# A change to a kernel

A Trainium2 kernel in raw Bass. Each change is traced through the code before it is run; then its result is given, and at the end why.

## The inputs

From the reference program:

~~~python
D_MODEL = 1024
BATCH = 1
SEQ = 256
DEPTH = 2
HEAD_DIM = 64
NA_HEADS = 8
DIFF_HEADS = 4
GQA_Q_HEADS = 8
GQA_KV_HEADS = 2
BRANCH_WIDTH = 512
N_BRANCHES = 3
D_FF = 2816
GRID_W = 64
NA_WIN_ROWS = 8
NA_WIN_COLS = 16
WINDOW = 128
BLOCK = 128
T5_BUCKETS = 32
T5_MAX_DIST = 128
T5_HEADS = DIFF_HEADS + GQA_Q_HEADS
NEG_INF = -1e30
EPS = 1e-6
PROJ_SPLITS = (
    NA_HEADS * HEAD_DIM, NA_HEADS * HEAD_DIM, NA_HEADS * HEAD_DIM,
    DIFF_HEADS * 2 * HEAD_DIM, DIFF_HEADS * 2 * HEAD_DIM, DIFF_HEADS * 2 * HEAD_DIM,
    GQA_Q_HEADS * HEAD_DIM, GQA_KV_HEADS * HEAD_DIM, GQA_KV_HEADS * HEAD_DIM,
)
W_IN_COLS = sum(PROJ_SPLITS)
PROJ_OFFSETS = tuple(sum(PROJ_SPLITS[:i + 1]) for i in range(len(PROJ_SPLITS) - 1))
DEPTH_2 = 1
CTX_LEN = 256
ATTN_HEADS = 8
ATTN_KV_HEADS = 2
GQA_GROUP = ATTN_HEADS // ATTN_KV_HEADS
RET_HEADS = 4
RET_QK_DIM = 64
RET_V_DIM = 128
ATTN_WIDTH = ATTN_HEADS * HEAD_DIM
RET_WIDTH = RET_HEADS * RET_V_DIM
PROJ_DIM = sum(PROJ_SIZES)
def setup_inputs(seed=0):
    out = dict(first_inputs(seed))
    for name, value in second_inputs(seed + 1).items():
        if name != "x":
            out[name + "_2"] = value
    return out
def setup_inputs(seed=0):
    import zlib
    import numpy as np
    out = dict(_drawn_inputs(seed))
    spreads = {}
    factors = {'b_gate': 8.0,
     'na_rpb': 3.671,
     'diff_subln_g': 3.543,
     'gqa_sink': 8.0,
     'b_ada_2': 5.007,
     'norm1_g_2': 3.627,
     'attn_q_norm_2': 8.0,
     'attn_k_norm_2': 8.0,
     'ret_gn_g_2': 5.542,
     'ret_gn_b_2': 8.0,
     'norm2_g_2': 3.077,
     'moe_b_grp_2': 8.0,
     'moe_b_exp_2': 7.673}
    for name, (base, spread) in spreads.items():
        noise = np.random.default_rng([zlib.crc32(name.encode()), seed]).standard_normal(out[name].shape)
        drawn = base * np.exp(spread * noise) if base else spread * noise
        out[name] = jnp.asarray(drawn.astype(out[name].dtype))
    for name, factor in factors.items():
        out[name] = (out[name] * factor).astype(out[name].dtype)
    return out
~~~

## The kernel

This version passes the check below. Parts that the changes do not touch are left out, as marked.

~~~python
import math
from contextlib import ExitStack
import numpy as np
import concourse.bass as bass
from concourse import mybir
ALU = mybir.AluOpType
ACT = mybir.ActivationFunctionType
F32 = mybir.dt.float32
FR = mybir.dt.float32r
U32 = mybir.dt.uint32
I32 = mybir.dt.int32
AX = mybir.AxisListType
P = 128
T = 256
TT = T // P
D = 1024
KD = D // P
DEPTH = 2
# ... lines 19 to 29 left out
SLOTS = 64
# ... lines 31 to 37 left out
RAW = 6
PAIRS = 4
PIECE = 1024
# ... lines 41 to 43 left out
CONST = {}
# ... lines 45 to 53 left out
VEC = {}
# ... lines 55 to 60 left out
def constants():
    c = np.zeros((P, CONST_N + 3 * P), np.float32)
    def put(name, a):
        at, n = CONST[name]
# ... lines 65 to 122 left out
LATE_BLOCK, LATE_TURNS = 1, 2
STORE_AT, REPEAT_AT, T5_AT, NA_AT = 20, (36, 42), 50, 56
NA_SHIFTS = 64
# ... lines 126 to 133 stand in the diff
    return j if 0 <= j < 24 and s != NORM_SPREAD else None
def turned_head(s):
# ... lines 136 to 153 left out
def stream_plan():
    plan = []
    def add(kind, key, c):
        plan.extend([(kind, key, c, 0), (kind, key, c, 1)])
    def ffn(key):
        for b in range(FF_BLOCKS + 1):
            if b < FF_BLOCKS:
                add("ffn_gate", key, b)
                add("ffn_up", key, b)
            if b:
                add("ffn_down", key, b - 1)
    for l in range(DEPTH):
        ffn((l, 0))
        for c in range(15):
            add("w_in", l, c)
        for s in range(MIX_STEPS):
            if s < 24:
                plan.append(("w_gate", l, s // 2, s % 2))
            j = merged_tile(s)
            if j is not None and j % 2 == 0:
                plan.append(("w_branch", l, j // 2, 0))
        for c in range(4):
            add("w_o", l, c)
        ffn((l, 1))
    for c in sorted(CHUNK_FIRST, key=CHUNK_FIRST.get):
        add("w_in2", 0, c)
    plan.extend(("w_out2", 0, c, half) for half in range(2) for c in OUT_ORDER[half])
    for pair in range(BLOCKS // 2):
# ... lines 182 to 188 stand in the diff
    def __call__(self, sem, n=1):
        self.seen[id(sem)] = self.seen.get(id(sem), 0) + n
# ... lines 191 to 199 left out
def build(nc, I, out):
    ctx = ExitStack()
    with ctx:
# ... lines 203 to 206 left out
        ps = ctx.enter_context(nc.psum_tensor("ps", [P, 8, 512], F32))
        with nc.sbuf_tensor("ring_over", [P, RING_OVER, LONG], F32) as ring_over:
            pass
        W = sb("W", [P, RAW, PIECE])
        WH = sb("WH", [P, PAIRS, PIECE], FR)
        WL = sb("WL", [P, PAIRS, PIECE], FR)
# ... lines 213 to 218 left out
        ones = sb("ones", [P, P])
        vec = sb("vec", [P, 256])
        eps = sb("eps", [P, 1])
# ... lines 222 to 230 left out
        subg = sb("subg", [P, 2])
# ... lines 232 to 261 left out
        def zone(*wanted):
            with ExitStack() as place_of:
                return [place_of.enter_context(nc.sbuf_tensor(*w)) for w in wanted]
        V, QK, yT, gT, Z, T5, S, PT, hh = zone(
# ... lines 266 to 268 left out
        _, ada_a, ada_b = zone(("V_only", [P, TT * 1152], F32), ("ada_a", [P, 2, PIECE], F32),
                               ("ada_b", [P, 2, PIECE], F32))
        ada_w = (ada_a, ada_b)
        mix_h = zone(("mix_h", [P, KD, T], FR))[0]
        mix_l = zone(("up_to_mix_l", [P, TT * 1152 + 22 * T], F32), ("mix_l", [P, KD, T], FR))[1]
        hid_h, hid_l = zone(("hid_h", [P, 2, 2 * T], FR), ("hid_l", [P, 2, 2 * T], FR))
        hT = zone(("gap", [P, ZONE // 4], F32), ("hT", [P, KD, T], F32))[1]
        h2h, h2l, XT, turned_place, Sel, Sel_a, SelW, SelW_a, SelT, sgE, hidE, hidT, yS, \
            place, slot, blocks, scan, first, ring_zone = zone(
            ("h2h", [P, TT, D], FR), ("h2l", [P, TT, D], FR), ("XT", [P, KD, QUAD * SLOTS], F32),
            ("turned_place", [P, LONG], F32),
            ("Sel", [P, TT, 2 * P], FR), ("Sel_a", [P, TT, 2 * P], F32), ("SelW", [P, 2, TT, P], F32),
# ... lines 281 to 292 left out
        lamrow = flat(T5[:, :, :])[:, 512:1024]
        lamprod = flat(T5[:, :, :])[:, 1024:1280]
        t5row = flat(T5[:, :, :])[0:12, 0:512]
# ... lines 296 to 301 stand in the diff
        Dm = gT[:, :, :].rearrange("p (h k) t -> p h k t", h=4)
        VR = flat(T5[:, :, :])[:, 0:2048].rearrange("p (a n) -> p a n", a=4)
        VA = flat(V[:, :, :])[:, 0:512].rearrange("p (a n) -> p a n", a=4)
# ... lines 305 to 308 left out
        def by_part(a, j):
            at = (j % 2) * 64
            return a[:, j // 2, :].rearrange("p (k m) -> p k m", k=KD)[:, :, at:at + 64]
        def const(name, rows=P):
            at, n = CONST[name]
            return C[0:rows, at:at + n]
        def col(name, k=0):
            return vec[:, VEC[name][0] + k:VEC[name][0] + k + 1]
        def cols(name):
            at, n = VEC[name]
            return vec[:, at:at + n]
# ... lines 320 to 322 left out
        na_scr = nc.dram_tensor("na_scr", (DEPTH * NA_H * NA_ROWS, P), F32, kind="Internal").ap()
        t5_scr = nc.dram_tensor("t5_scr", (12, 512), F32, kind="Internal").ap()
        na_rep = nc.dram_tensor("na_rep", (DEPTH * NA_H, NA_SHIFTS, NA_ROW), F32, kind="Internal").ap()
# ... lines 326 to 342 left out
        high_ready = ev("high_ready")
        low_ready = ev("low_ready")
        pair_used = ev("pair_used")
# ... lines 346 to 371 left out
        pv_free = ev("head_outputs_copied")
        merge_ready = ev("branch_product_ready")
# ... lines 374 to 376 left out
        dn_factor = ev("head_factors_ready")
        dn_spread = ev("head_factors_spread")
        gate_ready = ev("tanh_ready")
        yn_ready = ev("diff_norm_ready")
# ... lines 381 to 439 left out
        ada_summed = ev("ada_summed")
        plan = stream_plan()
# ... lines 442 to 447 stand in the diff
        def piece_place(i):
            if i < moe_at:
                return W[:, i % RAW, :], raw_loaded[i % RAW], 16 * (i // RAW + 1)
# ... lines 451 to 458 left out
        def may_split(n, used, free=0, ahead=PAIRS - 1):
            if n >= len(split_at):
                return False
            return n < used + free or (n < used + ahead and split_at[n] - RAW < split_at[max(used - 3, 0)])
        def split_place(n):
            return WH[:, n % PAIRS, :], WL[:, n % PAIRS, :], n - PAIRS
        block = ctx.enter_context(nc.Block())
        def piece_source(kind, key, c, half):
            if kind == "ffn_down":
                w = I["ffn_w_down"][key[0], key[1]]
                at = (2 * c + half) * P
                return w[at:at + P, :].rearrange("(k p) n -> p k n", p=P)
            if kind == "w_branch":
                return I["w_branch"][key, c // 4].rearrange("(k p) n -> p k n", p=P)[:, :, (c % 4) * 256:(c % 4 + 1) * 256]
            if kind in ("ffn_gate", "ffn_up"):
# ... lines 474 to 485 left out
        def _(sp):
# ... lines 487 to 506 left out
            def load_ada(u):
                if ada_earlier(u) is not None and ada_earlier(u) < SUMMED_FROM:
                    sp.wait_ge(ada_used, ada_earlier(u) + 1)
                if ada_earlier(u) is not None and ada_earlier(u) >= SUMMED_FROM:
                    sp.wait_ge(ada_summed, ada_earlier(u) - SUMMED_FROM + 1)
                for l in range(DEPTH):
# ... lines 513 to 518 stand in the diff
                                 w[:, 4 * half:4 * half + 4, u * 256:(u + 1) * 256])\
                        .then_inc(ada_loaded[ada_buffer(u)], 16)
            def first_experts(pieces):
                for n in pieces:
                    if n == RING_RAW:
                        sp.wait_ge(pair_used, len(split_at))
# ... lines 525 to 534 left out
                    if n < RING_RAW:
                        last = max(moe_at - RAW + (slot - moe_at) % RAW for slot in (2 * n, 2 * n + 1))
                        sp.wait_ge(plain_used, plain_no[last] + 1)
                    kind, e, c, half = plan[moe_at + n]
                    src = piece_source(kind, e, c, half)
                    tile, loaded, _ = piece_place(moe_at + n)
                    sp.dma_start(tile.rearrange("p (k n) -> p k n", k=src.shape[1]), src).then_inc(loaded, 16)
            def stream(first, last):
                expert = {}
                for i in range(first, last):
# ... lines 545 to 557 left out
                    if back >= 0:
                        if back in split_no:
                            sp.wait_ge(low_ready, split_no[back] + 1)
# ... lines 561 to 565 left out
                    tile, loaded, _ = piece_place(i)
                    sp.dma_start(tile.rearrange("p (k n) -> p k n", k=src.shape[1]), src).then_inc(loaded, 16)
                    if plan[i] == ("w_in2", 0, CHUNK[ORDER[0]], 0):
                        sp.dma_start(moe_const[:, :], I["consts"][:, CONST_MOE:]).then_inc(moe_load, 16)
                        sp.wait_ge(m_ready, KD * DEPTH)
# ... lines 571 to 577 left out
            def store_bias_rows():
                sp.wait_ge(pad_load, 16)
                sp.dma_start(na_scr, padt[0:DEPTH * NA_H * NA_ROWS, :]).then_inc(scr, 16)
# ... lines 581 to 628 left out
        def _(pe):
            due = Due()
            turns = Turns()
            st = {"taken": 0, "pairs": 0, "ada": 0, "plain": 0}
            def mm(o, lhsT, rhs, start, stop, then=None, **kw):
                ins = nc.tensor.matmul(o, lhsT, rhs, start=start, stop=stop, skip_group_check=True, **kw)
                if then is not None:
                    ins.then_inc(then, 1)
                elif st["pairs"]:
                    ins.then_inc(pair_used, st["pairs"])
                    st["pairs"] = 0
                elif st["ada"]:
                    ins.then_inc(ada_used, st["ada"])
                    st["ada"] = 0
                elif st["plain"]:
                    ins.then_inc(plain_used, st["plain"])
                    st["plain"] = 0
                return ins
# ... lines 647 to 649 left out
            def mm3(o, stat, mov, start, stop, then=None):
                mm(o, stat[0], mov[0], start, False)
                mm(o, stat[0], mov[1], False, False)
                mm(o, stat[1], mov[0], False, stop, then=then)
# ... lines 654 to 659 left out
            def take(kind):
# ... lines 661 to 663 left out
                if i in split_no:
                    n = split_no[i]
                    pe.wait_ge(low_ready, n + 1)
# ... lines 667 to 670 left out
            def done_pair(n=1):
                st["pairs"] += n
            def done_plain(n=1):
                st["plain"] += n
            def at(w, a, n=P):
                return w[0][:, a:a + n], w[1][:, a:a + n]
# ... lines 677 to 704 left out
            def squares_by_strip():
                for k in range(KD):
                    if k % 2 == 0:
                        pe.wait_ge(sq_ready, due(sq_ready))
                    at = k % 4 * 32
# ... lines 710 to 756 left out
            def ffn(l, i):
                for b in range(FF_BLOCKS + 1):
                    if b < FF_BLOCKS:
                        two_tiles("ffn_gate", begin(), h_wait=b == 0, then=work_ready)
# ... lines 761 to 763 left out
                        two_tiles("ffn_up", begin(), then=work_ready)
# ... lines 765 to 820 left out
            for l in range(DEPTH):
                ffn(l, 0)
                proj = {}
                for c in range(15):
                    bank = begin()
                    if c not in (4, 5, 10, 11, 14):
                        two_tiles("w_in", bank, h_wait=c == 0, then=work_ready)
# ... lines 828 to 848 left out
                chunk = {}
                def scores(s):
                    branch = s // 8
# ... lines 852 to 854 left out
                    for q in range(TT):
                        for e in range(2):
                            i = s % 8 + e
                            if branch == 0:
                                qt_, kt_ = i // 2, 4 + i // 2
                            elif branch == 1:
# ... lines 861 to 863 left out
                            mm(ps[:, QK_BANK + e, q * T:(q + 1) * T], QK[e * 64:e * 64 + 64, qt_, q * P:(q + 1) * P],
                               QK[e * 64:e * 64 + 64, kt_, :], True, True, then=qk_first if q else None)
                def head_values(u):
                    branch, i = u // 8, u % 8
                    if i <= 1:
                        dve_did(proj[{0: 5, 1: 11, 2: 14}[branch]])
                    pe.wait_ge(pt_ready, 20 * l + (u + 1 if branch == 0 else 8 + i // 2 + 1 if branch == 1 else u - 3))
                    pe.wait_ge(pv_free, 12 * l + u // 2)
                    if u + 2 == NORM_SUMS + 1:
                        pe.wait_ge(dn_root, l + 1)
                    for k in range(2):
                        if branch == 1:
                            mm(ps[:, PV_BANK, 0:T], V[:, k, 512 + (i // 2) * P:512 + (i // 2 + 1) * P],
                               PT[:, 1, k * T:(k + 1) * T], k == 0, k == 1, then=pv_ready if k else None)
                            continue
                        for e in range(2):
                            vc = (i - 1 + e) * 64 if branch == 0 else 1024 + (i // 4) * 64
                            mm(ps[e * 64:e * 64 + 64, PV_BANK, 0:T], V[:, k, vc:vc + 64], PT[:, e, k * T:(k + 1) * T],
                               k == 0, k == 1, then=pv_ready if k and e else None)
                for s in range(MIX_STEPS):
                    if s < 24:
                        if s % 2 == 0:
                            scores(s)
                        i = s % 8
                        m = l * 12 + s // 2
                        if i % 2 == 0 and s >= 4:
                            pe.wait_ge(gate_scaled, m - 1)
                        w = take("w_gate")
                        for f in range(2):
                            for j in range(4):
                                last = i % 2 == 1 and j == 3
                                mm3(ps[:, m % 2, f * T:(f + 1) * T], at(w, j * 256 + f * P),
                                    h_at(4 * (i % 2) + j), i % 2 + f + j == 0, last,
                                    then=gate_done if f and last else None)
                        done_pair()
                    j = merged_tile(s)
                    if j is not None:
                        branch, i = j // 8, j % 8
                        if i == 0:
                            if branch == 1:
                                pe.wait_ge(yn_ready, due(yn_ready, 4))
                            else:
                                pe.wait_ge(pv_free, 12 * l + 4 * (branch + 1))
                        if i % 2 == 0:
                            chunk["b"] = take("w_branch")
                        if j == 0:
                            pe.wait_ge(work_free, turns.n)
# ... lines 911 to 921 stand in the diff
                    if 0 <= u < 24:
                        pe.wait_ge(p_ready, due(p_ready))
                    if turned_head(s) is not None:
# ... lines 925 to 933 left out
                    if s == NORM_SUMS:
                        pe.wait_ge(sq_ready, due(sq_ready))
                        for h in range(4):
                            mm(ps[h * 32:h * 32 + 32, PV_BANK, 0:T], ones[:, 0:32], QK[:, h, :], True, True,
                               then=dn_sums if h == 3 else None)
                    if s == NORM_SPREAD:
                        pe.wait_ge(dn_factor, l + 1)
                        pe.wait_ge(pv_free, 12 * l + 9)
# ... lines 942 to 948 stand in the diff
                    for half in range(2):
                        w = take("w_o")
                        for f in range(2):
                            for j in range(4):
# ... lines 953 to 955 left out
                                mm3(ps[:, c, f * T:(f + 1) * T], at(w, j * 256 + f * P),
                                    (mix_h[:, k, :], mix_l[:, k, :]), half + f + j == 0, k == KD - 1,
                                    then=acc_ready if f and k == KD - 1 else None)
                        done_pair()
# ... lines 960 to 962 left out
            def product(ws, bank, g, half):
# ... lines 964 to 966 left out
                for j in range(4):
# ... lines 968 to 972 left out
                    for f in rows:
                        mm3(bank[:, f * T:(f + 1) * T], at(w, j * 256 + f * P), (src[0][:, k, :], src[1][:, k, :]),
# ... lines 975 to 1003 left out
            held = {}
# ... lines 1005 to 1031 left out
            for s in range(19):
                if s < 16:
# ... lines 1034 to 1038 left out
                    if s >= 2:
                        pe.wait_ge(exps, 24 * DEPTH + s - 1)
# ... lines 1041 to 1097 left out
            def logits_and_squares(b):
# ... lines 1099 to 1102 left out
                for k in (2 * b, 2 * b + 1):
                    at = k % 2 * 64
# ... lines 1105 to 1107 left out
                for k in (2 * b, 2 * b + 1):
                    at = k % 4 * 32
                    mm(squares[at:at + 32, 0:T], ones[:, 0:32], mT[:, k, :], k < 4, k >= 4,
                       then=sum_ready if k == KD - 1 else None)
            for half in range(2):
                if half == 0:
                    dve_did(pv_idx[15])
                    pe.wait_ge(exps, 24 * DEPTH + 16)
                for c in OUT_ORDER[half]:
# ... lines 1117 to 1122 left out
                    for f in range(2):
                        if half == 0 and c == OUT_ORDER[0][3] and f == 1:
                            group_factors(root)
                        for j in range(4):
                            k = 4 * half + j
                            if half and c == OUT_ORDER[1][0] and f == 0:
                                pe.wait_ge(m_ready, KD * DEPTH + j + 1)
# ... lines 1130 to 1198 left out
            def hidden_product(kind, pair, x_idx=None):
                bank = begin()
                for j in range(2):
                    w = [take(kind) for e in range(2)]
                    for i in range(4):
                        k = 4 * j + i
                        for e in range(2):
                            if x_idx is not None and k % 2 + e == 0:
                                dve_did(x_idx - 3 + k // 2)
                            at = (pair % 2 * 2 + e) * SLOTS
# ... lines 1209 to 1219 left out
            def down_product():
# ... lines 1221 to 1224 left out
                for j in range(2):
                    w = [take("moe_down") for e in range(2)]
                    for c in (2 * j, 2 * j + 1):
                        for half in range(2):
                            at = (c % 2) * D + half * 512
# ... lines 1230 to 1271 left out
        def _(act):
            due = Due()
            turns = Turns()
            st = {"split": 0, "used": 0}
# ... lines 1276 to 1278 left out
            def halves(free=0, ahead=PAIRS - 1):
                while may_split(st["split"], st["used"], free, ahead):
                    n = st["split"]
                    i = split_at[n]
                    act.wait_ge(raw_loaded[i % RAW], 16 * (i // RAW + 1))
                    high, _, before = split_place(n)
                    if before >= 0:
                        act.wait_ge(pair_used, before + 1)
                    nc.scalar.activation(high, W[:, i % RAW, :], ACT.Copy).then_inc(high_ready, 1)
                    st["split"] += 1
            def used(n, ahead=PAIRS - 1):
                st["used"] += n
                halves(ahead=ahead)
# ... lines 1292 to 1314 left out
            def split_to(n):
                while st["split"] < n:
                    i = split_at[st["split"]]
                    act.wait_ge(raw_loaded[i % RAW], 16 * (i // RAW + 1))
                    high, _, before = split_place(st["split"])
                    act.wait_ge(pair_used, before + 1)
                    nc.scalar.activation(high, W[:, i % RAW, :], ACT.Copy).then_inc(high_ready, 1)
# ... lines 1322 to 1357 left out
            def set_up():
# ... lines 1359 to 1362 left out
                nc.scalar.activation(lf[:, :], dect[:, :], ACT.Ln, bias=1.0).then_inc(act_setup, 1)
# ... lines 1364 to 1395 left out
            def rows(tile, at, n, src):
                act.dma_start(vrow[at:at + n, tile, :], src).then_inc(loads, 16)
# ... lines 1398 to 1412 left out
            for l in range(DEPTH):
# ... lines 1414 to 1416 left out
                for c in range(15):
                    used(2)
                    act.wait_ge(work_ready, turns.n + 1)
                    turns.step()
                    if c == 0:
                        strips_out()
# ... lines 1423 to 1431 stand in the diff
                            for q in range(TT):
                                nc.scalar.activation(es[:, b, q:q + 1], sink[:, l * 8 + h:l * 8 + h + 1], ACT.Exp,
                                                     bias=nm[:, b, q:q + 1])
                        for q in range(TT):
                            ins = nc.scalar.activation(S[:, b, q * T:(q + 1) * T], S[:, b, q * T:(q + 1) * T], ACT.Exp,
                                                       bias=nm[:, b, q:q + 1], accum_out=sm[:, b, q:q + 1])
                        ins.then_inc(exps, 1)
                        if s % 2 == 1:
                            act.wait_ge(gate_scaled, due(gate_scaled))
                            for f in range(2):
                                t = s - 1 + f
                                g = gT[:, (t // 8 % 2) * 8 + t % 8, :]
                                ins = nc.scalar.activation(g, g, ACT.Tanh, bias=bgh[:, l * 24 + t:l * 24 + t + 1],
                                                           scale=0.5)
                            ins.then_inc(gate_ready, 1)
                    if s == NORM_SUMS:
                        act.wait_ge(pv_free, 12 * l + 8)
                        nc.scalar.activation(QK[:, 0:4, :], yT[:, 4:8, :], ACT.Square).then_inc(sq_ready, 1)
                    if turned_head(s) is not None:
                        act.wait_ge(turned, due(turned))
                        nc.scalar.activation(PT[:, turned_head(s) % 2, :], ps[:, TURN_BANK, :], ACT.Copy)\
# ... lines 1453 to 1467 stand in the diff
            split_to(in2_at + 4)
            def evac_wait(n):
# ... lines 1470 to 1475 left out
            def side(kind, piece):
                if kind == "ss":
                    n = 512 if piece in (0, 1) else 256
                    bank = look()
                    nc.scalar.activation(PT[:, piece % 2, 0:n], bank[:, 0:n], ACT.Sqrt, bias=eps[:, :],
                                                 scale=1.0 / HD).then_inc(rms, 1)
                turns.step()
            def decay(h):
# ... lines 1484 to 1486 left out
                nc.scalar.activation(ctxd, dist, ACT.Exp, bias=lf256[:, h:h + 1], scale=lf[:, h:h + 1])
                nc.scalar.activation(tmpD.rearrange("p (a t) -> p a t", a=2), dist, ACT.Exp,
                                     bias=lf256[:, 4 + h:5 + h], scale=dect[:, 4 + h:5 + h])
# ... lines 1490 to 1529 left out
            nc.scalar.activation(S[:, 0, 0:T], bank[:, 0:T], ACT.Sqrt, bias=eps[:, :], scale=1.0 / P).then_inc(rms, 1)
# ... lines 1531 to 1583 left out
            nc.scalar.activation(rstd_of[:, :], rstd_of[:, :], ACT.Sqrt, bias=eps[:, :], scale=1.0 / D)\
# ... lines 1585 to 1591 left out
        def _(dve):
            due = Due()
            turns = Turns()
            st = {"split": 0, "used": 0}
# ... lines 1596 to 1604 left out
            def link(ins):
                ins.then_inc(order, 1)
                dve.wait_ge(order, due(order))
            def rests(free=0, ahead=PAIRS - 1):
# ... lines 1609 to 1614 stand in the diff
                    st["split"] += 1
            def used(n, ahead=PAIRS - 1):
                st["used"] += n
                rests(ahead=ahead)
            def low(k, gain):
                dve.wait_ge(norm_h, due(norm_h))
                v.scalar_tensor_tensor(out=hl[:, k, :], in0=xT[:, k, :], scalar=gain(k), in1=hh[:, k, :].bitcast(F32),
                                       op0=ALU.mult, op1=ALU.subtract).then_inc(h_ready, 1)
# ... lines 1623 to 1627 left out
            def update_and_split(scale, gain):
                update(0, scale)
                update(1, scale)
                low(0, gain)
                low(1, gain)
                update(2, scale)
                low(2, gain)
                low(3, gain)
                update(3, scale)
                for k in range(4, KD):
                    low(k, gain)
# ... lines 1639 to 1651 left out
            def norm_factor():
                dve.wait_ge(rms, due(rms))
                v.reciprocal(rstd[:, :], rs[:, :]).then_inc(rstd_ready, 1)
# ... lines 1655 to 1659 left out
            def split_to(n):
                while st["split"] < n:
                    i = split_at[st["split"]]
                    dve.wait_ge(high_ready, st["split"] + 1)
                    high, low, _ = split_place(st["split"])
                    v.tensor_tensor(low, W[:, i % RAW, :], high.bitcast(F32), ALU.subtract).then_inc(low_ready, 1)
# ... lines 1666 to 1679 left out
            def modulate_context():
                gains()
                for b in range(5):
# ... lines 1683 to 1689 left out
                    if b:
                        dve.wait_ge(ctx_high, b)
                        v.tensor_tensor(hc_l[:, 2 * b - 2:2 * b, :], cT[:, 2 * b - 2:2 * b, :],
                                        hc_h[:, 2 * b - 2:2 * b, :].bitcast(F32), ALU.subtract).then_inc(ctx_low, 1)
# ... lines 1694 to 1696 left out
                v.tensor_copy(rt[:, 1, 0:1], eps[:, :]).then_inc(lrow_ready, 1)
# ... lines 1698 to 1756 left out
            def ada_columns(u):
# ... lines 1758 to 1761 left out
                bias = cols("b_ada")[:, 2 * u:2 * u + 2].rearrange("p (a n) -> p a n", n=1).to_broadcast([P, 2, 2])
                give(v.tensor_tensor(MOD[:, 2 * u:2 * u + 2, :], bank[:, 0:4].rearrange("p (a n) -> p a n", n=2),
                                     bias, ALU.add))
            def late_vectors():
# ... lines 1766 to 1777 left out
                v.tensor_copy(rt[:, 1, 0:1], eps[:, :]).then_inc(t5r, 1)
# ... lines 1779 to 1804 left out
            def ffn(l, i):
                for b in range(FF_BLOCKS):
# ... lines 1807 to 1822 left out
                    v.tensor_tensor(hid_l[:, b % 2, :], hid_f[:, b % 2, :], hid_h[:, b % 2, :].bitcast(F32),
                                    ALU.subtract).then_inc(hid_ready, 1)
# ... lines 1825 to 1847 left out
            v.memset(ones[:, :], 1.0).then_inc(setup, 1)
            link(v.memset(padt, 0.0))
            v.memset(eps_sq[:, :], EPS * EPS)
            v.memset(eps[:, :], EPS).then_inc(pad_ready, 1)
# ... lines 1852 to 1857 left out
            for b in range(4):
# ... lines 1859 to 1861 left out
                v.tensor_copy(rt[:, 0, b:b + 1], eps[:, :]).then_inc(x_tiles, 1)
# ... lines 1863 to 1866 left out
            for l in range(DEPTH):
# ... lines 1868 to 1871 left out
                for c in range(15):
# ... lines 1873 to 1883 left out
                    if c in (4, 5, 10, 11):
                        at = (c - 4) * 256 if c < 6 else 512 + (c - 10) * 256
# ... lines 1886 to 1889 left out
                    elif c == 14:
                        v.tensor_tensor(QK[:, 20, :], bank[:, 0:T], rstd[:, :], ALU.mult)
                        v.tensor_tensor(QK[0:64, 21, :], bank[64:128, 0:T], rstd[0:64, :], ALU.mult)
                        v.tensor_tensor(QK[64:128, 21, :], bank[0:64, 0:T], rstd[64:128, :], ALU.mult)
# ... lines 1894 to 1897 left out
                    else:
                        tile = {0: 0, 1: 2, 2: 4, 3: 6, 6: 8, 7: 10, 8: 12, 9: 14, 12: 16, 13: 18}[c]
                        scale = HD ** -0.5 if c in (0, 1, 6, 7, 12, 13) else 1.0
                        give(v.scalar_tensor_tensor(out=QK[:, tile:tile + 2, :], in0=by_two(bank), scalar=scale,
                                                    in1=factor_by_two(), op0=ALU.mult, op1=ALU.mult))
                for s in range(MIX_STEPS):
                    if s < 24:
                        branch, i, b = s // 8, s % 8, s % 4
                        dve.wait_ge(qk_first, due(qk_first))
                        bank = ps[:, QK_BANK + s % 2, :]
                        table_b = Z[:, i, :] if branch == 0 else T5[:, i // 2 if branch == 1 else 4 + i, :]
# ... lines 1909 to 1912 left out
                        link(v.tensor_reduce(mx[:, b, :], S[:, b, :].rearrange("p (a n) -> p a n", a=2), AX.X, ALU.max))
                        if branch == 2:
                            v.tensor_scalar(nm[:, b, :], mx[:, b, :], sink[:, l * 8 + i:l * 8 + i + 1], -1.0,
# ... lines 1916 to 1923 stand in the diff
                        bank = ps[:, MERGE_BANK + j % 2, :]
                        g = gT[:, (branch % 2) * 8 + i, :]
                        if branch == 0:
                            v.tensor_tensor(mT[:, i, :], bank[:, 0:T], g, ALU.mult).then_inc(merge_free, 1)
                            dve.wait_ge(merge_free, due(merge_free))
                        else:
# ... lines 1930 to 1932 left out
                            if branch == 2:
# ... lines 1934 to 1936 left out
                                    mixed_low(i - 1)
                            else:
                                link(ins)
# ... lines 1940 to 1955 stand in the diff
                            dve.wait_ge(gate_done, due(gate_done))
                            v.tensor_tensor(gT[:, (branch % 2) * 8 + i - 1:(branch % 2) * 8 + i + 1, :],
# ... lines 1958 to 1960 left out
                        if branch == 2:
                            link(v.tensor_tensor(sm[:, b, :], sm[:, b, :], es[:, b, :], ALU.add))
                        link(v.reciprocal(rc[:, b, :], sm[:, b, :]))
                        if branch == 1 and i % 2 == 1:
                            link(v.tensor_scalar(rc[:, b, :], rc[:, b, :], neglam[:, l:l + 1], None, ALU.mult))
                        for q in range(TT):
                            part = S[:, b, q * T:(q + 1) * T]
                            if branch == 1 and i % 2 == 1:
# ... lines 1969 to 1974 left out
                        if branch == 1 and i % 2 == 0:
                            dve.wait_ge(p_ready, l * 24 + s + 1)
                        if s % 2 == 1:
# ... lines 1978 to 1987 stand in the diff
                    update_and_split(0.5, lambda k: col("norm_g", (l + 1) * 24 + k))
                else:
# ... lines 1990 to 1993 left out
            def both(dst, swapped, src):
                v.tensor_copy(QK[0:64, swapped, :], src[64:128])
                return v.tensor_copy(QK[64:128, swapped, :], src[0:64])
            def side(kind, piece):
                n = 512 if piece in (0, 1, 4, 5) else 256
                r = raw[:, piece, 0:n]
                if kind == "ss":
# ... lines 2001 to 2003 left out
                    give(v.reciprocal(rr, rr))
                    given()
                    gain = qg[:, :] if piece < 2 else col("k_gain")
                    dst = QK[:, 4, :] if piece == 3 else r
                    ins = v.scalar_tensor_tensor(out=dst, in0=r, scalar=gain, in1=rr, op0=ALU.mult, op1=ALU.mult)
                    if piece == 3:
                        link(ins)
                        both(4, 6, QK[:, 4, :])
# ... lines 2012 to 2036 left out
            for p, g in enumerate(ORDER):
# ... lines 2038 to 2048 left out
                elif g <= 10:
                    a = 2 if g in (7, 9) else 0
                    at = 0 if g in (7, 8) else 256
# ... lines 2052 to 2068 left out
            for s in range(19):
                if s < 16:
# ... lines 2071 to 2078 left out
                    v.tensor_copy(rt[:, 2, 0:1], eps[:, :]).then_inc(ret_a, 1)
                    if -1 <= s - RESIDUAL_AT - 1 < KD:
                        normed_residual(s - RESIDUAL_AT - 1)
                if 0 <= s - 1 < 16:
                    b = (s - 1) % 4
                    dve.wait_ge(exps, due(exps))
                    v.reciprocal(rc[:, b, 0:1], sm[:, b, 0:1]).then_inc(rc_ready, 1)
# ... lines 2086 to 2111 left out
            for h in range(4):
                v.scalar_tensor_tensor(out=yT[:, 4 + h, :], in0=mT[:, h, :], scalar=col("gn_b", h),
                                       in1=QK[:, 14 + h, :], op0=ALU.add, op1=ALU.mult).then_inc(m_ready, 1)
# ... lines 2115 to 2129 left out
            v.reciprocal(rtok[:, :], rstd_of[:, :]).then_inc(rtok_ready, 1)
# ... lines 2131 to 2180 left out
            v.tensor_tensor(args[:, :, 4:5], best[:, 1, :, 1:2], best[:, 1, :, 0:1], ALU.subtract).then_inc(route_a, 1)
# ... lines 2182 to 2213 left out
            def block_table():
# ... lines 2215 to 2253 left out
                v.tensor_copy(rt[:, 3, 0:1], eps[:, :]).then_inc(table_ready, 1)
# ... lines 2255 to 2378 left out
            v.reciprocal(lamt[:, 0:TT], rstd_of[:, :]).then_inc(last_norm, 1)
            dve.wait_ge(last_norm, 1)
            for q in range(2):
                v.scalar_tensor_tensor(out=otok[:, 0, q * 512:(q + 1) * 512], in0=ps[:, q, :],
                                       scalar=lamt[:, 0:1], in1=final_rows[:, q * 512:(q + 1) * 512],
# ... lines 2384 to 2390 stand in the diff
          "ret_decay_fwd_2", "ret_decay_bwd_2", "ret_gn_g_2", "ret_gn_b_2", "w_out_2", "norm2_g_2", "moe_w_grp_2",
          "moe_b_grp_2", "moe_w_exp_2", "moe_b_exp_2", "moe_w_gate_2", "moe_w_up_2", "moe_w_down_2",
          "final_norm_g_2"]
# ... lines 2394 to 2407 left out
~~~

## The check

Each version is built for the chip and then run in the instruction-level simulator with its race detector on. The run must end, and the outputs must be finite and agree with the reference within bounds. A version can fail by a data race, a semaphore race, a deadlock, NaN or inf, wrong values, a read of memory that it has not written, or a refusal by the build. The simulator fills memory that was never written with NaN and refuses most reads of bytes that still belong to an earlier tile. The race detector takes semaphore waits and drains, with what follows from them, as order. Queue order serves between TensorE's matmuls and transposes, except in the row-tile case below; on another engine it does not order a compute instruction's write after an earlier compute instruction's read, whatever the distance. It also counts as data races, when nothing orders them, two engines on one PSUM bank and 32-partition quadrant, reads included; two matmuls from different row tiles of one tiling mode into one bank and quadrant; and two Pool instructions in which different Q7 cores both read or both write the same 16 partitions, the cores being counted from each operand's start partition. A wait on an engine's compute instruction covers its earlier compute instructions. Most reads of SBUF or PSUM bytes last written under another tensor's name are refused, padding included.

## Change 1, to the kernel above

~~~diff
--- before.py
+++ after.py
@@ -126,8 +126,6 @@
 MIX_STEPS = 37
 NORM_SUMS, NORM_SPREAD = 18, 20
 QK_BANK, TURN_BANK, PV_BANK, MERGE_BANK = 2, 4, 5, 6
-MIX_HALVES = (28, 31)
-MIX_RESTS = (29, 32)
 SPREAD_BANKS = (PV_BANK, MERGE_BANK, MERGE_BANK + 1, 1)
 def merged_tile(s):
     j = s - 12 if s < NORM_SPREAD else s - 13
@@ -182,7 +180,7 @@
         for kind in ("moe_gate", "moe_up", "moe_down"):
             plan.extend((kind, 2 * pair + e, j, 0) for j in range(2) for e in range(2))
     return plan
-SPLIT = ("ffn_gate", "ffn_up", "ffn_down", "w_in", "w_gate", "w_in2", "w_o")
+SPLIT = ("ffn_gate", "ffn_up", "ffn_down", "w_in", "w_gate", "w_branch", "w_in2", "w_o")
 class Due:
     def __init__(self):
         self.seen = {}
@@ -296,6 +294,9 @@
         bucket = flat(T5[:, :, :])[0:32, 1280:1792]
         ada_row = PT[:, 1, :].rearrange("p (a n) -> p a n", a=2)
         cT = gT[:, 8:16, :]
+        _, QK_r, yT_r = zone(("before_QK", [P, TT * 1152], F32), ("QK_r", [P, 22, T], FR), ("yT_r", [P, 12, T], FR))
+        y_high = (*(yT_r[:, k, :] for k in range(4)), *(QK_r[:, 12 + k, :] for k in range(4)), *(yT_r[:, 8 + k, :] for k in range(4)))
+        y_low = (*(QK_r[:, 4 + k, :] for k in range(4)), *(yT_r[:, 4 + k, :] for k in range(4)), *(QK_r[:, 16 + k, :] for k in range(4)))
         nT = flat(T5[:, :, :])[:, 0:2048].rearrange("p (k t) -> p k t", k=KD)
         hc_l = zone(("up_to_yT", [P, TT * 1152 + 22 * T], F32), ("hc_l", [P, KD, T], FR))[1]
         hc_h = zone(("up_to_VR", [P, TT * 1152 + 50 * T + NA_H * 6 * 64 + 2048], F32), ("hc_h", [P, KD, T], FR))[1]
@@ -442,6 +443,10 @@
         split_at = [i for i, piece in enumerate(plan) if piece[0] in SPLIT]
         split_no = {i: n for n, i in enumerate(split_at)}
         plain_no = {i: n for n, i in enumerate(i for i in range(len(plan)) if i not in split_no)}
+        pool_first = [split_no[plan.index(("w_gate", l, 0, 0))] for l in range(DEPTH)]
+        pool_last = [split_no[plan.index(("w_branch", l, 11, 0))] for l in range(DEPTH)]
+        def split_by_pool(n):
+            return any(pool_first[l] <= n <= pool_last[l] for l in range(DEPTH))
         in2_at = split_no[plan.index(("w_in2", 0, CHUNK[ORDER[0]], 0))]
         moe_at = plan.index(("moe_gate", 0, 0, 0))
         rest_at = plan.index(("moe_gate", COMMON, 0, 0))
@@ -513,6 +518,7 @@
                     if u == first_ada(l, 1):
                         sp.wait_ge(qk_free, 24 * (l + 1))
                         sp.wait_ge(yn_ready, 4 * (l + 1))
+                        sp.wait_ge(merge_ready, 24 * l + 16)
                 w = I["w_ada_2"][0].rearrange("(k p) n -> p k n", p=P)
                 for half in range(2):
                     sp.dma_start(ada_w[ada_buffer(u)][:, half, :].rearrange("p (k n) -> p k n", k=4),
@@ -911,11 +917,11 @@
                         if j >= 2:
                             pe.wait_ge(merge_free, 24 * l + j - 1)
                         for k in range(4):
-                            mm(ps[:, MERGE_BANK + j % 2, 0:T],
-                               chunk["b"][:, k * 256 + (i % 2) * P:k * 256 + (i % 2 + 1) * P],
-                               yT[:, branch * 4 + k, :], k == 0, k == 3, then=merge_ready if k == 3 else None)
+                            mm3(ps[:, MERGE_BANK + j % 2, 0:T], at(chunk["b"], k * 256 + (i % 2) * P),
+                                (y_high[branch * 4 + k], y_low[branch * 4 + k]), k == 0, k == 3,
+                                then=merge_ready if k == 3 else None)
                         if i % 2 == 1:
-                            done_plain()
+                            done_pair()
                     if value_heads(s) is not None:
                         head_values(value_heads(s))
                     u = s - 1
@@ -942,7 +948,7 @@
                         pe.wait_ge(merge_free, 24 * l + 8)
                         pe.wait_ge(gate_scaled, 12 * l + 10)
                         for h in range(4):
-                            mm(ps[:, SPREAD_BANKS[h], 0:T], ones[h * 32:h * 32 + 1, :], QK[h * 32:h * 32 + 1, 5, :],
+                            mm(ps[:, SPREAD_BANKS[h], 0:T], ones[h * 32:h * 32 + 1, :], QK[h * 32:h * 32 + 1, 8, :],
                                True, True, then=dn_spread)
                 pe.wait_ge(pt_ready, due(pt_ready))
                 for c in range(4):
@@ -1423,9 +1429,10 @@
                     if c == 1:
                         root()
                 for s in range(MIX_STEPS):
+                    j = merged_tile(s)
+                    used((s < 24) + (j is not None and j % 2 == 0))
                     if s < 24:
                         b = s % 4
-                        used(1)
                         act.wait_ge(smax, due(smax))
                         if s >= 16:
                             h = s - 16
@@ -1453,15 +1460,12 @@
                             .then_inc(pt_ready, 1)
                     if s == NORM_SUMS:
                         act.wait_ge(dn_sums, due(dn_sums))
-                        nc.scalar.activation(QK[:, 5, :], ps[:, PV_BANK, 0:T], ACT.Sqrt, bias=eps[:, :],
+                        nc.scalar.activation(QK[:, 8, :], ps[:, PV_BANK, 0:T], ACT.Sqrt, bias=eps[:, :],
                                              scale=1.0 / P).then_inc(dn_root, 1)
-                    if s in MIX_HALVES:
-                        used(1, ahead=0)
-                    j = merged_tile(s)
                     if j is not None and j >= 16:
                         act.wait_ge(m_ready, due(m_ready))
                         nc.scalar.activation(mix_h[:, j - 16, :], mT[:, j - 16, :], ACT.Copy).then_inc(mix_high, 1)
-                used(2, ahead=0)
+                used(4, ahead=0)
                 round_and_square(lambda k: col("norm_g", l * 24 + 16 + k), mixed=True)
                 ffn(l, 1)
             block_squares()
@@ -1609,6 +1613,11 @@
                 while may_split(st["split"], st["used"], free, ahead):
                     n = st["split"]
                     i = split_at[n]
+                    if split_by_pool(n):
+                        st["split"] += 1
+                        continue
+                    if n and split_by_pool(n - 1):
+                        dve.wait_ge(low_ready, n)
                     dve.wait_ge(high_ready, n + 1)
                     high, low, _ = split_place(n)
                     v.tensor_tensor(low, W[:, i % RAW, :], high.bitcast(F32), ALU.subtract).then_inc(low_ready, 1)
@@ -1916,8 +1925,8 @@
                                                      ALU.max, ALU.mult).then_inc(smax, 1)
                         else:
                             v.tensor_scalar(nm[:, b, :], mx[:, b, :], -1.0, None, ALU.mult).then_inc(smax, 1)
-                        used(1)
                     j = merged_tile(s)
+                    used((s < 24) + (j is not None and j % 2 == 0))
                     if j is not None:
                         branch, i = j // 8, j % 8
                         dve.wait_ge(merge_ready, due(merge_ready))
@@ -1940,16 +1949,28 @@
                     u = value_heads(s)
                     if u is not None:
                         dve.wait_ge(pv_ready, due(pv_ready))
-                        v.tensor_copy(yT[:, u // 2, :], ps[:, PV_BANK, 0:T]).then_inc(pv_free, 1)
+                        if u // 8 == 1:
+                            v.tensor_copy(yT[:, u // 2, :], ps[:, PV_BANK, 0:T]).then_inc(pv_free, 1)
+                        else:
+                            link(v.tensor_copy(y_high[u // 2], ps[:, PV_BANK, 0:T]))
+                            v.tensor_tensor(y_low[u // 2], ps[:, PV_BANK, 0:T], y_high[u // 2].bitcast(F32), ALU.subtract)\
+                                .then_inc(pv_free, 1)
                     if s == NORM_SUMS + 1:
                         dve.wait_ge(dn_root, due(dn_root))
-                        v.reciprocal(QK[:, 5, :], QK[:, 5, :]).then_inc(dn_factor, 1)
+                        v.reciprocal(QK[:, 8, :], QK[:, 8, :]).then_inc(dn_factor, 1)
                     if s == NORM_SPREAD:
                         for h in range(4):
                             dve.wait_ge(dn_spread, due(dn_spread))
-                            v.scalar_tensor_tensor(out=yT[:, 4 + h, :], in0=yT[:, 4 + h, :], scalar=subg[:, l:l + 1],
-                                                   in1=ps[:, SPREAD_BANKS[h], 0:T],
-                                                   op0=ALU.mult, op1=ALU.mult).then_inc(yn_ready, 1)
+                            ins = v.scalar_tensor_tensor(out=yT[:, 4 + h, :], in0=yT[:, 4 + h, :],
+                                                         scalar=subg[:, l:l + 1], in1=ps[:, SPREAD_BANKS[h], 0:T],
+                                                         op0=ALU.mult, op1=ALU.mult)
+                        link(ins)
+                        for h in range(4):
+                            ins = v.tensor_copy(y_high[4 + h], yT[:, 4 + h, :])
+                        link(ins)
+                        for h in range(4):
+                            v.tensor_tensor(y_low[4 + h], yT[:, 4 + h, :], y_high[4 + h].bitcast(F32), ALU.subtract)\
+                                .then_inc(yn_ready, 1)
                     if s < 24:
                         branch, i, b = s // 8, s % 8, s % 4
                         if s % 2 == 1:
@@ -1978,10 +1999,8 @@
                             dve.wait_ge(gate_ready, due(gate_ready))
                             g = flat(gT[:, (branch % 2) * 8 + i - 1:(branch % 2) * 8 + i + 1, :])
                             link(v.tensor_scalar(g, g, 0.5, 0.5, ALU.mult, ALU.add))
-                    if s in MIX_RESTS:
-                        used(1, ahead=0)
                 mixed_low(KD - 1)
-                used(2, ahead=0)
+                used(4, ahead=0)
                 update_mixed(1.0, lambda k: col("norm_g", l * 24 + 16 + k))
                 ffn(l, 1)
                 if l + 1 < DEPTH:
@@ -2384,7 +2403,13 @@
                                        op0=ALU.mult, op1=ALU.mult).then_inc(otile, 1)
         @block.gpsimd
         def _(pool):
-            pass
+            for l in range(DEPTH):
+                pool.wait_ge(low_ready, pool_first[l])
+                for n in range(pool_first[l], pool_last[l] + 1):
+                    pool.wait_ge(high_ready, n + 1)
+                    high, low, _ = split_place(n)
+                    nc.gpsimd.tensor_tensor(low, W[:, split_at[n] % RAW, :], high.bitcast(F32), ALU.subtract)\
+                        .then_inc(low_ready, 1)
 _NAMES = ["x", "w_in", "w_branch", "w_gate", "b_gate", "w_o", "norm_g", "final_g", "ffn_w_gate", "ffn_w_up",
           "ffn_w_down", "na_rpb", "diff_lambda", "diff_subln_g", "gqa_sink", "rel_bias_table", "c_2", "ctx_2",
           "c_ctx_2", "w_ada_2", "b_ada_2", "norm1_g_2", "w_in_2", "attn_q_norm_2", "attn_k_norm_2",
~~~

### Trace

1. Hunks in order.
- `MIX_HALVES` and `MIX_RESTS` go.
- `SPLIT` gains `w_branch`, so its pieces use the WH/WL pair slots and `pair_used`.
- New views `QK_r`, `yT_r`, `y_high`, `y_low` (FR) lie over QK and yT.
- `pool_first`, `pool_last` and `split_by_pool` number the pieces of the mix.
- SP gains a `merge_ready` wait before an ada load.
- PE: the branch product becomes `mm3` with `done_pair()`. The spread factors are read from QK tile 8, no longer 5.
- ACT: `used((s < 24) + (j even))` at the head of a step, root into QK 8, `used(4, ahead=0)` at the end.
- DVE: `rests` skips Pool's pieces and waits once after them. The head copy gives high and low; the norm spread gives high and low.
- Pool computes the lows of the mix pieces and increments `low_ready`.

2. Do the views lie where intended? V takes TT*1152 = 2304 floats, then QK 22*T, then yT. The view `hc_l` starts at `TT * 1152 + 22 * T` as `up_to_yT`, so `QK_r` and `yT_r` match.

3. Does `y_low` of branch 0 (QK tiles 4..7) overwrite keys in use? Tile 4+u//2 is read by the scores of heads u and u+1. DVE writes it after `pv_ready` for that head pair, which follows those scores on PE. Branch 2 uses QK 16..19, the query tiles of the same pairs, likewise finished. Branch 1's high parts go to QK 12..15 at s=20, while branch 1's scores were s=8..15. PE reads QK 4..7 during s=12..19, and the root, formerly in tile 5 at s=18, now goes to tile 8, a query tile of branch 1 no longer read. These close.

4. `mix_l` lies over yT tiles 0..7. Its first write comes with `mixed_low(i - 1)` at j=17, after `merge_ready` for j=17, so PE has finished j=15. Branch 2 reads yT 8..11 and QK 16..19, outside it. Closed.

5. ada buffers: from float 2304 they cover 4096 floats, QK tiles 0..15. These now hold `y_low` of branch 0 and `y_high` of branch 1. `sp.wait_ge(merge_ready, 24 * l + 16)` covers j=0..15. Where in the stream that load stands is left out, so a stall of SP there cannot be settled.

6. DVE neighbours. Head copy: `link(v.tensor_copy(y_high...))` precedes the subtraction; `pv_free` is on the second read of PV_BANK. Spread: four writes, link, four copies, link, four in-place subtractions over yT 4..7. The second link orders those writes after the copies' reads. `yn_ready` still totals 4 per layer. PE waits for it at j=8 (s=21) before it reuses the merge and PV banks. Bank 1 is next used at s=22. Closed.

7. `low_ready` has two incrementing engines. Pool starts with `wait_ge(low_ready, pool_first[l])`, when DVE's lows below that are complete. DVE resumes with `dve.wait_ge(low_ready, n)` once Pool's last is in. The increments are in turn, so no wait is met by a mixture. Pool's low slot: `high_ready` n+1 follows ACT's `pair_used` wait, so it carries the same order as the high slot. Operands are in SBUF, never PSUM, legal for Pool.

8. Can ACT stall with `used(2)`? At s=12 let the gate piece be a and branch piece 0 be a+1. After `used(2)`, U = a+2 and n may reach a+4. That needs `pair_used >= a+1`, reached on the first branch mm of s=12. PE reaches it on waits for `pv_free`, `work_free` and the pair of a+1, which ACT split already. No cycle. DVE's wait near the end: at s=31 (j=18) it wants the low of j=22's piece, four behind which is j=14's piece, done after s=28. No cycle there either.

9. Does `pair_used` say which piece is free? `split_place(n)` gives `before = n - PAIRS`, and ACT waits `pair_used >= before + 1`. This takes pieces as finished in numerical order. By `stream_plan`, the order is: s=12 gate = a; branch (j=0,1) = a+1; s=13 gate = a+2.

10. PE by hand.
- s=12: `take("w_gate")` gives a, its mms run, `done_pair()`. Then `chunk["b"] = take("w_branch")` gives a+1. The first mm3 of j=0 carries the pending increment: `pair_used` = a+1. j=0 is even, so no `done_pair()` for a+1.
- s=13: `take("w_gate")` gives a+2, its mms run, `done_pair()`, one pending. Then j=1, k=0: `mm(o, stat[0], mov[0], start, False)` has `then=None` and st["pairs"] is 1, so that mm carries `pair_used` += 1, to a+2.
- The other 11 mms of j=1 still read WH and WL in slot (a+1)%4. Only after them comes the `done_pair()` that stands for a+1.

So the count a+2 means a and a+2 are finished, not a+1.

11. Who takes that slot? n = a+5, since (a+5)%4 = (a+1)%4. ACT at s=13 calls `used(1)`, so U = a+3. `may_split(a+5)`: a+5 < a+6 holds. All pieces of the mix are now split, so `split_at[a+5] - RAW` is `split_at[a-1]`, less than `split_at[U-3]` = `split_at[a]`. It goes ahead: waits for raw data and `pair_used >= a + 2`, then writes `WH[:, (a+5)%4, :]`.

12. Is there another order between this write and the 11 remaining mms? The raw load of a+5 waits for the low of a-1, long before. ACT's last waits at s=12 concern earlier PE work. The call to `used` stands before `smax` and every other wait of s=13. None covers the end of j=1. Pool then writes `WL` of the same slot on `high_ready` a+6, equally unordered.

13. Was it closed before? `w_branch` used `done_plain()` and raw slots with `plain_used`, and the pair sequence held only gates, finished in order. The new interleaving breaks that; it recurs for each branch chunk while s < 24 (s=13, 15, 17, 19, and s=22 with j=9). From s=24 on, no gate stands between the even and the odd tile.

14. Weighing: the write of ACT into WH against PE's reads is unordered on every schedule, in layer 0 at s=13, before any numerical comparison. Wrong values could follow, but the race detector meets the unordered pair first. The finding to forecast is a data race on WH (and WL) caused by an early `pair_used`.

Verdict before the run: it fails with a data race (chance of passing: 4 in 100).

### Result

The version failed with a data race.

~~~text
RaceCondition: Single-core race (core 0)
WRITE(WH) without proper synchronization with prior op READ(WH) which is PE instruction #2876, but this WRITE is only synchronized with PE instructions through #2875.
Prior Instruction I-5312 :  PE Matmult out=[dt.float32@ps_set+3584:[[4096, 128], [1, 256]]] in=[dt.float32r@QK_r_set+1024:[[5632, 128], [1, 256]], dt.float32r@WH_set+1152:[[4096, 128], [1, 128]]] start_tensor_calc=False stop_tensor_calc=False tile_size=(128, 128) tile_position=(0, 0) 
Current Instruction I-17527 : ACT Activation wait:S[pair_used]>=110 out=[dt.float32r@WH_set+1024:[[4096, 128], [1, 1024]]] in=[dt.float32@W_set+5120:[[6144, 128], [1, 1024]], 0, 1, 0] func=ActivationFunctionType.Copy  update:S[high_ready]++1
~~~

## Trying a fix

Steps 9 to 11 already found this fault. The gate piece of step 13 raises `pair_used` while `chunk["b"]` is still read. ACT I-17527 passes `pair_used>=110` and writes WH at 1024; PE #2876 (I-5312) still reads `WH_set+1152`. The gate's count must follow the branch piece's.

~~~diff
--- before.py
+++ after.py
@@ -902,5 +902,6 @@
                                     h_at(4 * (i % 2) + j), i % 2 + f + j == 0, last,
                                     then=gate_done if f and last else None)
-                        done_pair()
+                        if merged_tile(s) is None or merged_tile(s) % 2 == 0:
+                            done_pair()
                     j = merged_tile(s)
                     if j is not None:
@@ -922,5 +923,5 @@
                                 then=merge_ready if k == 3 else None)
                         if i % 2 == 1:
-                            done_pair()
+                            done_pair(2 if s < 24 else 1)
                     if value_heads(s) is not None:
                         head_values(value_heads(s))
~~~

Gates at s=13, 15, 17, 19 and 22 are counted only with the branch piece taken before them, so every `pair_used` value names a finished prefix, and the total is unchanged. ACT now waits for the odd tile at those steps. PE reaches the next carrying matmul on pieces split a step earlier, so no cycle is seen. The larger risk is a fault hidden so far, such as SP stalled at the `merge_ready` wait, whose place in the stream is left out. Chance of passing: 73 in 100.

The patched version passed the check.

The run confirms the cause: the race is gone and the wait feared in the forecast ends. The version was not run on a chip. The patch cures the fault, since a count now follows the reads it stands for. It gives up the earlier release of the held gates' slots; the views and Pool's lows stay. The two hunks were tested only together.

## Why change 1 failed

The rule is in `split_place`: `before = n - PAIRS` with a wait for `before + 1` frees the right slot only if pieces are reported done in numerical order. Before the change `w_branch` stood outside, under `done_plain()` and `plain_used`, and the gates of the mix finished in order. A chip would be exposed too: the Trainium skill's architecture overview calls unsynchronised concurrent access to the same memory a real hazard.

The trace in hindsight. The forecast was right, and steps 9 to 12 decided it. Step 3 names the heads wrongly: `head_values` takes its columns at `(i - 1 + e) * 64`, so its `u` is odd and the scores that read tile 4+u//2 are those of heads u-1 and u; they do come before `pv_ready` of that pair, so the order drawn there holds. Step 8 is incomplete: at s=31 DVE's `rests` also reaches the first `w_o` piece, whose slot belongs to the j=16 chunk, finished at s=30, so there is still no cycle. Step 5's open doubt, the place of the ada load in SP's stream, rests on left-out lines; the patched version keeps that wait and ends. The `WL` race of step 12 was not reported separately; the same repair removes it.

To carry over. When a new kind of piece joins a slot ring freed by a running count, list the order in which the consumer takes pieces beside the order in which it reports them done. A piece held across a later one's release makes the count free the wrong slot.
